# A change to a kernel

A Trainium2 kernel in raw Bass. Each change is traced through the code before it is run; then its result is given, and at the end why.

## The inputs

From the reference program:

~~~python
D_MODEL = 1024
BATCH = 1
SEQ = 256
DEPTH = 2
CTX_LEN = 256
GRID_W = 64
N_BRANCH = 3
BRANCH_W = D_MODEL // 2
RET_HEADS = 4
RET_DK = BRANCH_W // RET_HEADS
DIFF_HEADS = 4
DIFF_DV = BRANCH_W // DIFF_HEADS
DIFF_DQK = DIFF_DV // 2
MLP_GROUPS = 4
MLP_GW = BRANCH_W // MLP_GROUPS
CHUNK = 128
RET_CHUNK = 128
Q_BLOCK = 128
ROPE_BASE = 10000.0
EPS = 1e-6
KV_SIZES = (BRANCH_W, BRANCH_W, BRANCH_W, BRANCH_W)
REST_SIZES = (BRANCH_W,) * 7 + (N_BRANCH * D_MODEL,)
IN_SIZES = KV_SIZES + REST_SIZES
KV_COLS = 4 * BRANCH_W
IN_COLS = KV_COLS + 7 * BRANCH_W + N_BRANCH * D_MODEL
HEAD_DIM = 64
SB_HEADS = 8
FOX_HEADS = 8
DSA_HEADS = 8
DSA_KV_HEADS = 2
DSA_GROUP = DSA_HEADS // DSA_KV_HEADS
IDX_HEADS = 4
IDX_DIM = 64
BRANCH_WIDTH = SB_HEADS * HEAD_DIM
D_FF = 4 * D_MODEL
ROPE_THETA = 500000.0
ROT_DIM = HEAD_DIM // 4
TOPK_MAX = 256
NORM_EPS = 1e-6
COL_TOTAL = sum(COL_SIZES)
COL_SPLITS = tuple(sum(COL_SIZES[:i + 1]) for i in range(len(COL_SIZES) - 1))
def setup_inputs(seed=0):
    out = dict(first_inputs(seed))
    for name, value in second_inputs(seed + 1).items():
        if name != "x":
            out[name + "_2"] = value
    return out
def setup_inputs(seed=0):
    import zlib
    import numpy as np
    out = dict(_drawn_inputs(seed))
    spreads = {}
    factors = {'diff_lambda_k': 4.013, 'g_mix_2': 2.68, 'g_final_2': 2.712}
    for name, (base, spread) in spreads.items():
        noise = np.random.default_rng([zlib.crc32(name.encode()), seed]).standard_normal(out[name].shape)
        drawn = base * np.exp(spread * noise) if base else spread * noise
        out[name] = jnp.asarray(drawn.astype(out[name].dtype))
    for name, factor in factors.items():
        out[name] = (out[name] * factor).astype(out[name].dtype)
    return out
~~~

## The kernel

This version passes the check below. Parts that the changes do not touch are left out, as marked.

~~~python
import math
from contextlib import ExitStack, contextmanager
import numpy as np
import concourse.bass as bass
from concourse import mybir
F32, F32R, BF16, I32 = mybir.dt.float32, mybir.dt.float32r, mybir.dt.bfloat16, mybir.dt.int32
ACT, ALU, AX = mybir.ActivationFunctionType, mybir.AluOpType, mybir.AxisListType
P = 128
D = 1024
S = 256
TT = S // P
KT = D // P
CH = 512
SLAB_K = 2
MODZ, MODW, MODN = 8, 3, 256
SLOTS = 4
DEPTH = 2
W = 512
# ... lines 19 to 21 left out
H1, DK1 = 4, 128
H2, DH = 8, 64
# ... lines 24 to 30 left out
QA, KA, VA, QB, KB, VB, FL, QC, KC, VC, QI, KI, WI, GL = np.cumsum(
    [0, W, W, W, W, W, W, NF, W, 128, 128, 256, 64, NI]).tolist()
IN2 = GL + 3 * D
RK, RV, DKc, DV, RQ, RG, DQ, DG, MU, MV, MG = (i * W for i in range(11))
# ... lines 35 to 53 left out
def constants():
    p = np.arange(P)
    tok = np.arange(S, dtype=np.float32)
    rows, cols = (np.arange(S) // 64).astype(np.float32), (np.arange(S) % 64).astype(np.float32)
# ... lines 58 to 72 left out
    parts = dict(
        ident=np.eye(P, dtype=np.float32), rope_r=angles(DK1), rope_d=angles(DH), reach=reach,
# ... lines 75 to 99 left out
def build(nc, g, out):
# ... lines 101 to 110 left out
    with ExitStack() as ctx:
# ... lines 112 to 131 left out
        hhi = sb("hhi", [P, KT, S], F32R)
        hlo = sb("hlo", [P, KT, S], F32R)
        tb = place["at"]
        tT = sb("tT", [P, 4, H1, S])
# ... lines 136 to 151 left out
        normed = sb_at("normed", [P, TT, D], F32, place["o"] + D * 4)
        cb = place["at"]
        state = sb("state", [P, H1, 2, DK1])
        cdkT = sb("cdkT", [P, H1, S])
# ... lines 156 to 179 left out
        ident, later, every, upto = cst["ident"], cst["later"], cst["every"], cst["upto"]
# ... lines 181 to 228 left out
        g_banks = ctx.enter_context(nc.psum_tensor("G", [P, 4, CH], F32))
        a_banks = ctx.enter_context(nc.psum_tensor("A", [P, 4, CH], F32))
        G = [g_banks[:, i] for i in range(4)]
        A = [a_banks[:, i] for i in range(4)]
# ... lines 233 to 243 left out
        mod_used, mod_copied = sem("mod_used"), sem("mod_copied")
        gate_ready = sem("gate_ready")
# ... lines 246 to 253 left out
        projected, evacuated, out_projected, out_evacuated = (sem(n) for n in (
            "projected", "evacuated", "out_projected", "out_evacuated"))
        mod_turned, modT_ready = sem("mod_turned"), sem("modT_ready")
        ws_turned, wsT_ready = sem("ws_turned"), sem("wsT_ready")
# ... lines 258 to 265 left out
        roped, turned, turned_copied = sem("roped"), sem("turned"), sem("turned_copied")
        state_v, state_sum, state_copied = sem("state_v"), sem("state_sum"), sem("state_copied")
# ... lines 268 to 300 left out
        def _(sp):
            w = Tally(sp)
            def slab(mat, row, col, slot, n=CH):
                sp.wait_ge(lo_ready, w(lo_ready))
                src = mat[bass.ds(row, SLAB_K * P), bass.ds(col, n)].rearrange("(k p) n -> p k n", p=P)
                sp.dma_start(raw[:, slot, :, 0:n], src).then_inc(raw_full[slot], 16)
            def chunk(mat, row, col, n=CH):
                for s in range(SLOTS):
                    slab(mat, row + s * SLAB_K * P, col, s, n)
# ... lines 310 to 313 left out
            def mod_slab():
# ... lines 315 to 318 left out
                src = flat["w_mod"][l * D + q * SLAB_K * P:l * D + (q + 1) * SLAB_K * P, c * CH:(c + 1) * CH]
                src = src.rearrange("(k p) n -> p k n", p=P)
                if i < 4 * SLOTS:
                    if i >= MODZ:
                        sp.wait_ge(mod_used, w(mod_used))
                    sp.dma_start(modz[:, i % MODZ], src).then_inc(modz_full[i % MODZ], 16)
                else:
# ... lines 326 to 329 left out
                    sp.dma_start(modw[:, i % MODW], src).then_inc(modw_full[i % MODW], 16)
# ... lines 331 to 333 left out
            def merge(wb, wo, row_b, row_o):
                for u in range(6):
                    for s in range(2):
                        slab(wb, row_b + (u % 3) * W + s * SLAB_K * P, (u // 3) * CH, 2 * (u % 2) + s)
                for s0 in (0, 2):
                    for n in range(D // CH):
                        for s in range(2):
                            slab(wo, row_o + (s0 + s) * SLAB_K * P, n * CH, 2 * n + s)
            for n, (is_x, l, full) in enumerate(PASSES):
                if full:
                    beside = (range(3, 3 + 6 * SLOTS), range(3 + 2 * SLOTS, 3 + 4 * SLOTS), (), ())[n]
                    for c, col in enumerate([RK, RQ, DKc, DQ, RV, DV] + LATE):
                        for s in range(SLOTS):
                            slab(flat["w_in"], l * D + s * SLAB_K * P, col, s)
                            if c * SLOTS + s in beside:
                                mod_slab()
                    for c in range(3 * D // CH):
                        chunk(flat["w_in"], l * D, MG + W + c * CH)
                else:
                    with w.loop(4, {lo_ready.name: SLOTS}) as i:
                        chunk(flat["w_in"], l * D, i * CH)
                if full:
                    merge(flat["w_branch_out"], flat["w_out"], l * 3 * W, l * D)
            for l in range(DEPTH):
                for col, n in FIRST:
                    chunk(flat["w_in_2"], l * D, col, n)
                with w.loop(5, {lo_ready.name: SLOTS}) as i:
                    chunk(flat["w_in_2"], l * D, i * CH)
                chunk(flat["w_in_2"], l * D, VB)
                with w.loop(6, {lo_ready.name: SLOTS}) as i:
                    chunk(flat["w_in_2"], l * D, i * CH + GL)
                merge(flat["w_branch_2"], flat["w_out_2"], l * 3 * W, l * D)
                def down(row):
                    for n in range(D // CH):
                        for s in range(2):
                            slab(flat["w_down_2"], row + s * SLAB_K * P, n * CH, 2 * n + s)
                chunk(flat["w_up_2"], l * D, 0)
                with w.loop(FF // CH - 1, {lo_ready.name: 2 * SLOTS}) as i:
                    chunk(flat["w_up_2"], l * D, i * CH + CH)
                    down(l * FF + i * CH)
                down(l * FF + FF - CH)
            for t in range(TT):
                for c in range(D // CH):
                    cols = slice(c * CH, (c + 1) * CH)
                    sp.wait_ge(out_ready, w(out_ready))
                    sp.dma_start(out[0][t * P:(t + 1) * P, cols], x[:, t, cols]).then_inc(out_stored, 16)
# ... lines 380 to 388 left out
        @block.scalar
        def _(act):
            w = Tally(act)
            def link(ins):
                ins.then_inc(act_step, 1)
                act.wait_ge(act_step, w(act_step))
# ... lines 395 to 411 stand in the diff
                split(SLOTS - 1)
            def late_slab(n, dst, banks, scale=None, func=ACT.Copy):
                c, s = divmod(n, SLOTS)
                if s < SLOTS - 1:
                    act.wait_ge(weights_used, w(weights_used))
                else:
                    for t in range(TT):
                        act.wait_ge(late_projected, w(late_projected))
                        act.activation(dst[c][t], banks[t][:], func, scale=1.0 if scale is None else scale[t])\
# ... lines 421 to 425 left out
            def columns(dst, c):
                return [dst[:, t, bass.ds(c, CH)] for t in range(TT)]
            def norm(src):
                for t in range(TT):
                    ins = act.activation(junk[:], src[:, t], ACT.Square, accum_out=ss[:, t:t + 1])
                    link(ins)
                act.activation(rms[:, 0:TT], ss[:, 0:TT], ACT.Sqrt, bias=eps[:], scale=1.0 / D).then_inc(rms_ready, 1)
            def turned_high(scale, shift, banks=HB):
                for q in range(4):
                    act.wait_ge(h_turned, w(h_turned))
                    for k in range(2 * q, 2 * q + 2):
                        part = banks[q][:, (k % 2) * S:(k % 2 + 1) * S]
                        if shift is None:
                            ins = act.activation(hhi[:, k], part, ACT.Copy, scale=scale(k))
                        else:
                            ins = act.activation(hhi[:, k], part, ACT.Identity, scale=scale(k), bias=shift(k))
                    ins.then_inc(h_high, 1)
            def copy_turned(dsts, scales):
                for n, (dst, scale) in enumerate(zip(dsts, scales)):
                    act.wait_ge(turned, w(turned))
                    act.activation(dst, A[n % 4][:, 0:dst.shape[-1]], ACT.Copy, scale=scale).then_inc(turned_copied, 1)
            def split_high(dsts, bank=0):
                for n, dst in enumerate(dsts, bank):
                    act.wait_ge(split_turned, w(split_turned))
                    act.activation(dst, A[n % 4][:], ACT.Copy).then_inc(split_hi, 1)
            def two_kt(buf, n=KT):
                return [buf[:, 2 * q:2 * q + 2, :].rearrange("p k s -> p (k s)") for q in range(n // 2)]
            def square_sum(src, t, n):
                part = ss[:, 2 * n + t:2 * n + t + 1]
                act.activation(junk[:, n * CH:(n + 1) * CH], src, ACT.Square, accum_out=part).then_inc(squared, 1)
                act.wait_ge(squared, w(squared))
                if n == 0:
                    act.activation(dev[:, t:t + 1], part, ACT.Identity, scale=1.0 / D, bias=eps[:]).then_inc(dev_ready, 1)
                else:
                    act.wait_ge(dev_ready, w(dev_ready))
                    act.activation(rms[:, t:t + 1], part, ACT.Sqrt, scale=1.0 / D, bias=dev[:, t:t + 1]).then_inc(rms_ready, 1)
# ... lines 462 to 466 left out
            def merge(more, in_first, final=False, beside=None, first=0):
                for u in range(first, 6):
                    branch(u)
                    if u == 4:
                        split_high(two_kt(hhi)[0:2])
                    if beside is not None:
                        beside(u)
                for s in range(SLOTS):
                    if s == 2:
                        split_high(two_kt(hhi)[2:4], 2)
                    act.wait_ge(weights_used, w(weights_used))
                    split(s)
                if final:
                    for c in range(D // CH):
                        act.wait_ge(gate_spread, w(gate_spread))
                        act.activation(gate_row[:, c * CH:(c + 1) * CH], A[c][:], ACT.Copy).then_inc(gate_copied, 1)
# ... lines 483 to 495 left out
                for n in range(D // CH):
                    act.wait_ge(weights_used, w(weights_used))
                    split(2 * n)
                    for t in range(TT):
                        act.wait_ge(projected, w(projected))
                        act.activation(oproj[:, t, n * CH:(n + 1) * CH], G[2 * n + t][:], ACT.Copy).then_inc(out_evacuated, 1)
# ... lines 502 to 517 left out
            def mod_copy(bank, dst):
                act.wait_ge(mod_used, w(mod_used, SLOTS))
                act.activation(dst, bank[:, 0:MODN], ACT.Copy).then_inc(mod_copied, 1)
            def setup_rest():
                act.wait_ge(lg_ready, w(lg_ready))
                act.activation(lgt[:, 2], lgt[:, 1], ACT.Exp, scale=-1.0).then_inc(lg_exp, 1)
# ... lines 524 to 527 left out
            for n, (is_x, l, full) in enumerate(PASSES):
# ... lines 529 to 540 left out
                a = 0 if is_x else 1
# ... lines 542 to 547 left out
                def decays(heads, l):
                    for h in heads:
                        if h >= 2:
                            act.wait_ge(decay_built, w(decay_built))
                        act.activation(e[:, h % 2, 0], dists[l][0], ACT.Exp, scale=lg[:, l, 0, h:h + 1])
                        act.activation(e[:, h % 2, 1], dists[l][1], ACT.Exp, scale=lg[:, l, 1, h:h + 1]).then_inc(decay_exp, 1)
                if is_x:
                    pass_by(0)
                else:
                    evacuate(0, columns(z, RK), ACT.Copy)
                if n == 0:
                    mod_copy(A[2], moddrop[:, 0])
                def reach(l):
                    for a in range(4):
                        for d in range(2):
# ... lines 563 to 568 stand in the diff
                if n == 0:
                    act.wait_ge(lg_ready, w(lg_ready))
                    act.wait_ge(tables_in, w(tables_in, 16 * N_TABLE[l]))
                    decays((0, 1), l)
                if is_x:
                    pass_by(1)
                else:
                    evacuate(1, columns(z, RQ if full else RV), ACT.Copy)
                if n == 0:
# ... lines 578 to 581 left out
                    copy_ws()
# ... lines 583 to 587 left out
                def copy_states():
                    for h in range(H1):
                        act.wait_ge(state_sum, w(state_sum))
                        act.activation(state[:, h].rearrange("p d n -> p (d n)"), A[h % 4][:, 0:2 * DK1], ACT.Copy,
                                       scale=DK1 ** -0.5).then_inc(state_copied, 1)
                if is_x:
                    pass_by(0)
                else:
                    evacuate(0, columns(z, DKc), ACT.Copy)
                if n == 0:
                    mod_copy(A[2], modkept[0])
                if n == 1:
                    mod_copy(A[0], modkept[4])
                if n == 2:
                    act.wait_ge(x_updated, w(x_updated))
                    norm(x)
                    copy_states()
                    decays((2, 3), l)
# ... lines 606 to 640 stand in the diff
                    late_slab(i, late_dst, G[2:4])
                m = H1 * TT
                nk = 2 * S if is_x else S
                late = 2 * (H1 + 1)
                for i in range(m + 2):
                    if i >= 2:
                        h, t = divmod(i - 2, TT)
                        act.wait_ge(diff_out, w(diff_out))
                        act.activation(o[:, 2, t, h * P:(h + 1) * P], G[i % 2][:, 0:P], ACT.Copy).then_inc(diff_read, 1)
                        act.activation(rtmp[:, 2 + t, h * P:(h + 1) * P], G[i % 2][:, 0:P], ACT.Square,
                                       accum_out=ss[:, 8 + t * H1 + h:9 + t * H1 + h]).then_inc(diff_read, 1)
# ... lines 652 to 663 left out
                    if 1 <= i <= m:
                        j = i - 1
                        act.wait_ge(diff_turned, w(diff_turned))
                        act.activation(aT[:, j % 2, 0:nk], A[2 * (j % 2)][:, 0:nk], ACT.Copy).then_inc(diff_aT, 1)
# ... lines 668 to 676 left out
                act.activation(rms[:], ss[:], ACT.Sqrt, bias=eps[:], scale=1.0 / P).then_inc(rms_ready, 1)
                act.wait_ge(late_evacuated, w(late_evacuated, len(LATE) * TT))
                late_slab(late, late_dst, G[2:4])
                for i, c in enumerate((RG, DG, MG)):
# ... lines 681 to 696 left out
                def beside_merge(u):
# ... lines 698 to 701 left out
                    if u == 2 and n < 2:
                        norm(cx if is_x else x)
# ... lines 704 to 717 left out
            def layer(l):
# ... lines 719 to 724 left out
                scale = [rstd[:, t:t + 1] for t in range(TT)]
                for n, (col, width) in enumerate(FIRST):
                    evacuate(n % 2, [z2[:, t, col:col + width] for t in range(TT)], ACT.Copy, scale)
                with w.loop(2, pair_counts(2)) as i:
                    for p in (1, 0):
                        evacuate(p, columns(z2, i * (2 * CH) + (1 - p) * CH), ACT.Copy, scale)
# ... lines 731 to 738 left out
                act.activation(fg[:, 1], fg[:, 1], ACT.Exp, scale=-1.0).then_inc(forget_exp, 1)
# ... lines 740 to 743 left out
                for i in range(STEPS + 2):
                    if 1 <= i <= STEPS:
# ... lines 746 to 750 left out
                        else:
                            act.wait_ge(sm_turned, w(sm_turned))
                            act.activation(own[:, 1], bank[:, :, 0:3 * P], ACT.Copy).then_inc(sm_copied, 1)
# ... lines 754 to 768 left out
                    if i >= 2 and i % 2 == 1:
                        grp, q = divmod((i - 2) // 2, 2)
                        act.wait_ge(heads_out, w(heads_out))
                        act.activation(two_kt(ohi[:, grp], 4)[q], OUT[q][:], ACT.Copy).then_inc(split_hi, 1)
# ... lines 773 to 790 left out
                def relu(j):
                    for t in range(TT):
                        act.wait_ge(projected, w(projected))
                        act.activation(frelu[:, t], UP[j % 2][t][:], ACT.Relu, scale=scale[t]).then_inc(ff_relu, 1)
# ... lines 795 to 808 left out
                def squared_high(j, high=uhi):
                    for n, dst in enumerate(two_kt(high, 4)):
                        act.wait_ge(split_turned, w(split_turned))
                        act.activation(dst, UP[j % 2][n][:], ACT.Copy).then_inc(split_hi, 1)
# ... lines 813 to 840 left out
        def _(dve):
# ... lines 842 to 845 left out
            def norm(src):
                dve.wait_ge(rms_ready, w(rms_ready))
                link(dve.reciprocal(rstd[:, 0:TT], rms[:, 0:TT]))
                for t in range(TT):
                    dve.tensor_scalar(normed[:, t], src[:, t], rstd[:, t:t + 1], None, ALU.mult).then_inc(norm_ready, 1)
# ... lines 851 to 878 left out
            def last_residual(src):
                for t in range(TT):
# ... lines 881 to 888 left out
                    for c in range(D // CH):
                        cols = slice(c * CH, (c + 1) * CH)
# ... lines 891 to 894 left out
            def residual(src):
                for c in range(D // CH):
                    dve.wait_ge(gate_spread, w(gate_spread))
                    cols = slice(c * CH, (c + 1) * CH)
# ... lines 899 to 903 left out
                for c in range(D // CH):
                    for t, bank in enumerate((A[2 + c], A[c])):
                        cols = slice(c * CH, (c + 1) * CH)
# ... lines 907 to 982 left out
            src = ang[:, 1]
            for c in turn:
                link(dve.scalar_tensor_tensor(ang[:, 2], ang[:, 3], -c, src, ALU.mult, ALU.add))
                src = ang[:, 2]
# ... lines 987 to 991 left out
            for n, (is_x, l, full) in enumerate(PASSES):
# ... lines 993 to 996 left out
                a = 0 if is_x else 1
# ... lines 998 to 1006 left out
                def state_values():
                    dve.wait_ge(reach_ready, w(reach_ready))
                    for h in range(H1):
                        if h >= 2 and full:
                            dve.wait_ge(state_sum, w(state_sum))
                        for t in range(TT):
                            dst = e[:, h % 2, t] if full else z[:, h // 2, (RQ, DQ)[h % 2]:(RQ, DQ)[h % 2] + W].rearrange(
                                "p (t n) -> p t n", t=TT)[:, t]
                            for d in range(2):
                                ins = dve.tensor_scalar(dst[:, d * DK1:(d + 1) * DK1],
                                                        z[:, t, RV + h * DK1:RV + (h + 1) * DK1],
                                                        reachv[:, 2 * t, d, h:h + 1], None, ALU.mult)
                        ins.then_inc(state_v, 1)
                    dve.wait_ge(state_sum, w(state_sum, 2 if full else H1))
                if n == 2:
                    residual(x)
                    dve.wait_ge(evacuated, w(evacuated, 4 * TT))
# ... lines 1024 to 1026 left out
                    dve.wait_ge(evacuated, w(evacuated, 2 * TT))
                    continue
                if n == 0:
                    dve.wait_ge(tables_in, w(tables_in, 16 * N_TABLE[l]))
                    decays(range(H1), l)
                if n == 0:
                    dve.wait_ge(mod_turned, w(mod_turned))
                    gate_rows(A[1], 0, l).then_inc(gate_ready, 1)
                    dve.wait_ge(gate_ready, w(gate_ready))
                dve.wait_ge(evacuated, w(evacuated, 2 * TT))
                if is_x:
                    for c, (col, heads, table) in enumerate(((RK, H1, rope_r), (RQ, H1, rope_r), (DKc, 2 * H1, rope_d),
                                                             (DQ, 2 * H1, rope_d))):
# ... lines 1040 to 1050 left out
                            dve.tensor_tensor(v[:, t, :, 1], x2, s1, ALU.add).then_inc(rope_done, 1)
                        dve.wait_ge(rope_done, w(rope_done, TT))
                    if n == 1:
                        dve.wait_ge(mod_turned, w(mod_turned))
                        shift_scale(A[2], 1).then_inc(modT_ready, 1)
                        gate_rows(A[2], 2 * KT, 1).then_inc(gate_ready, 1)
                        dve.wait_ge(modT_ready, w(modT_ready))
# ... lines 1058 to 1065 stand in the diff
                        dve.tensor_tensor(e[:, i % 2, 0], A[i % 2][:], decay[:, i], ALU.mult).then_inc(ret_weights, 1)
                    if i >= 1:
                        h = i - 1
                        if is_x:
                            dve.wait_ge(ret_cross, w(ret_cross))
                            cross = A[2 + h % 2][:].rearrange("p (t d n) -> p t d n", t=TT, d=2)
                            for t in range(TT):
# ... lines 1073 to 1083 left out
                        if is_x:
# ... lines 1085 to 1088 left out
                def squares(b, at):
                    ob = o[:, b].rearrange("p t (h n) -> p (t h) n", h=H1)
                    sq = rtmp[:].rearrange("p a n -> p (a n)")[:, 0:TT * W].rearrange("p (q n) -> p q n", q=TT * H1)
                    link(dve.tensor_tensor(sq, ob, ob, ALU.mult))
                    return dve.tensor_reduce(ss[:, at:at + 8], sq, AX.X, ALU.add)
                dve.wait_ge(ret_read, w(ret_read, H1))
                m = H1 * TT
                nk = 2 * S if is_x else S
# ... lines 1097 to 1130 left out
                for b, at in ((0, 0), (2, 8)):
                    ob = o[:, b].rearrange("p t (h n) -> p (t h) n", h=H1)
# ... lines 1133 to 1135 left out
                for t in range(TT):
                    dve.wait_ge(mlp_mixed, w(mlp_mixed))
                    for b in range(4):
                        cols = slice(MU + b * P, MU + (b + 1) * P)
                        ins = dve.scalar_tensor_tensor(o[:, 1, t, b * P:(b + 1) * P], A[t][:, b * P:(b + 1) * P],
                                                       bs[:, l, b:b + 1], z[:, t, cols], ALU.add, ALU.mult)
# ... lines 1142 to 1158 left out
            def layer(l):
                turned_low(lambda k: gT[:, 0, bass.ds(l, 1), k], None, HB_DOWN if l else HB_OUT)
                token_scale()
                dve.wait_ge(evacuated, w(evacuated, 2 * TT + 3 * TT))
# ... lines 1163 to 1186 left out
                dve.wait_ge(evacuated, w(evacuated, 5 * TT))
# ... lines 1188 to 1243 left out
                for t in range(TT):
                    for c in range(D // CH):
                        dve.wait_ge(out_projected, w(out_projected))
                        cols = slice(c * CH, (c + 1) * CH)
# ... lines 1248 to 1257 left out
                def squared_low(j, high=uhi, low=ulo):
                    for n, (hi, lo) in enumerate(zip(two_kt(high, 4), two_kt(low, 4))):
# ... lines 1260 to 1269 left out
                for t in range(TT):
                    for n in range(D // CH):
                        dve.wait_ge(ff_done, w(ff_done))
                        cols = slice(n * CH, (n + 1) * CH)
                        ins = dve.tensor_tensor(x[:, t, cols], x[:, t, cols], DOWN[n][t][:], ALU.add)
# ... lines 1275 to 1280 left out
            def final(t):
# ... lines 1282 to 1285 left out
                for c in range(D // CH):
                    cols = slice(c * CH, (c + 1) * CH)
                    dve.scalar_tensor_tensor(x[:, t, cols], x[:, t, cols], rstd[:, t:t + 1], gfin[:, cols], ALU.mult, ALU.mult)\
# ... lines 1289 to 1292 left out
        def _(pe):
# ... lines 1294 to 1298 left out
            def slab(banks, hi, lo, s, n=CH, tiles=TT, ready=projected, fresh=False, slot=None, free=None):
                pe.wait_ge(lo_ready, w(lo_ready))
                if fresh:
                    pe.wait_ge(h_split, w(h_split))
                for t in range(tiles):
                    if free is not None:
                        pe.wait_ge(free, w(free))
                    for kk in range(SLAB_K):
                        k = s * SLAB_K + kk
                        cols = slice(t * P, (t + 1) * P)
                        ins = product(banks[t][:, 0:n], hi[:, k, cols], lo[:, k, cols], s if slot is None else slot, kk, n,
                                      k == 0, k == KT - 1)
                    if s == SLOTS - 1:
                        ins.then_inc(ready, 1)
                if s < SLOTS - 1:
                    ins.then_inc(weights_used, 1)
            def chunk(banks, hi, lo, n=CH, free=None, tiles=TT, ready=projected, fresh=False):
                for s in range(SLOTS):
                    if s == 0 and free is not None:
                        pe.wait_ge(free, w(free, tiles))
                    slab(banks, hi, lo, s, n, tiles, ready, fresh)
            def late_slab(n, banks):
                c, s = divmod(n, SLOTS)
                slab(banks, hhi, hlo, s, ready=late_projected, free=late_evacuated if s == 0 and c > 0 else None)
            def turn_heads(blocks):
                count = (len(blocks) + 1) // 2
                for n in range(count):
                    if n >= 4:
                        pe.wait_ge(turned_copied, w(turned_copied))
                    for b, blk in enumerate(blocks[2 * n:2 * n + 2]):
                        for t in range(TT):
                            ins = pe.transpose(A[n % 4][:, b * S + t * P:b * S + (t + 1) * P], blk(t), ident)
                    ins.then_inc(turned, 1)
                pe.wait_ge(turned_copied, w(turned_copied, min(count, 4)))
            def turn_split(srcs, bank=0, settle=True):
                count = len(srcs) // 2
                for n in range(bank, bank + count):
                    if n >= 4:
                        pe.wait_ge(split_lo, w(split_lo))
                    for b in range(2):
                        for t in range(TT):
                            ins = pe.transpose(A[n % 4][:, b * S + t * P:b * S + (t + 1) * P], srcs[2 * (n - bank) + b](t),
                                               ident)
# ... lines 1342 to 1351 stand in the diff
                            ins = pe.transpose(HB[q][:, b * S + t * P:b * S + (t + 1) * P], src[:, t, k * P:(k + 1) * P], ident)
                    ins.then_inc(h_turned, 1)
            def turn_by_token(src, banks):
                for t in range(TT):
                    pe.wait_ge(x_updated, w(x_updated))
                    for q in range(4):
                        for b in range(2):
                            k = 2 * q + b
                            ins = pe.transpose(banks[q][:, b * S + t * P:b * S + (t + 1) * P], src[:, t, k * P:(k + 1) * P], ident)
                        if t == TT - 1:
                            ins.then_inc(h_turned, 1)
            def close_by_token(banks, hi, lo, k0, ready, split_waits=False):
                for t in range(TT):
                    for n in range(D // CH):
                        for s in range(2):
# ... lines 1367 to 1370 left out
                            for kk in range(SLAB_K):
                                k = k0 + s * SLAB_K + kk
                                cols = slice(t * P, (t + 1) * P)
                                ins = product(banks[n][t][:], hi[:, k, cols], lo[:, k, cols], 2 * n + s, kk, CH,
# ... lines 1375 to 1377 left out
                            elif t == TT - 1:
                                ins.then_inc(weights_used, 1)
            def pair_counts(n):
                return {lo_ready.name: SLOTS * n, evacuated.name: TT * n}
# ... lines 1382 to 1385 left out
            def mod_slab(bank):
                i = mods["n"]
                mods["n"] += 1
                ring, full, size = (modz, modz_full, MODZ) if i < 4 * SLOTS else (modw, modw_full, MODW)
                q = i % SLOTS
                pe.wait_ge(full[i % size], w(full[i % size], 16))
# ... lines 1392 to 1398 left out
            def mod_turn(bank, at, src, last=True):
                for b in range(CH // P):
                    h, j = divmod(b, 2)
                    ins = pe.matmul(bank[:, at + 2 * b:at + 2 * b + 2], src[:, j * P:(j + 1) * P], pick[:, h],
# ... lines 1403 to 1405 left out
            def branch(u):
                b = u % 3
                for s in range(2):
                    slot = 2 * (u % 2) + s
                    pe.wait_ge(lo_ready, w(lo_ready))
                    for t in range(TT):
                        if s == 0 and u >= 2:
                            pe.wait_ge(merged, w(merged))
                        for kk in range(SLAB_K):
                            k = s * SLAB_K + kk
                            cols = slice(t * P, (t + 1) * P)
                            ins = product(G[2 * (u % 2) + t][:], ohi[:, b, k, cols], olo[:, b, k, cols], slot, kk, CH,
# ... lines 1418 to 1422 left out
            def merge(ready, y, gate=None, late_bank=False, first=0):
# ... lines 1424 to 1433 left out
                for s in range(2):
                    slab(G[0:2], hhi, hlo, s)
                if gate is not None:
                    for c in range(D // CH):
                        for b in range(CH // P):
                            ins = pe.matmul(A[c][:, b * P:(b + 1) * P], gate[:, c * (CH // P) + b].to_broadcast([P, P]), ident,
# ... lines 1440 to 1443 left out
                for s in range(2):
                    slab(G[2:4], hhi, hlo, s, slot=2 + s)
                pe.wait_ge(split_lo, w(split_lo, 2))
                if ready is out_projected:
                    close_by_token([G[0:2], G[2:4]], hhi, hlo, 4, ready)
                    return
                for n in range(D // CH):
                    for s in range(2):
                        slab(G[2 * n:2 * n + 2], hhi, hlo, 2 + s, ready=ready, slot=2 * n + s)
            pe.wait_ge(lo_ready, w(lo_ready, SLOTS))
            for n, (is_x, l, full) in enumerate(PASSES):
                if n == 0:
                    pe.wait_ge(silu_c, w(silu_c))
                    for c in range(4):
                        if c == 3:
                            pe.wait_ge(consts_in, w(consts_in, 16 * N_CONST))
                            pe.wait_ge(norm_ready, w(norm_ready, TT))
                            turn_tokens(normed)
                        for s in range(SLOTS):
                            mod_slab((A[0], A[1], G[0], G[1])[c])
                    for c in range(4):
                        pe.wait_ge(mod_copied, w(mod_copied))
# ... lines 1466 to 1472 stand in the diff
                    for s in range(SLOTS):
                        slab(G[2 * c:2 * c + 2], hhi, hlo, s, fresh=c == 0, ready=rope_in if is_x else projected)
                        if n == 0:
                            mod_slab(A[2 + c])
                def turn_ws():
                    pe.wait_ge(tables_in, w(tables_in, 16 * N_TABLE[l]))
                    for b in range(4):
                        ins = pe.transpose(A[0][:, b * P:(b + 1) * P], wsins[l][:, b], ident)
                    ins.then_inc(ws_turned, 1)
                if n == 0:
                    turn_ws()
                    for c in range(2):
                        pe.wait_ge(mod_copied, w(mod_copied))
                        mod_turn(A[1], 8 * c, moddrop[:, c], c == 1)
                def sum_states():
                    for h in range(H1):
                        pe.wait_ge(state_v, w(state_v))
                        for t in range(TT):
                            values = e[:, h % 2, t, 0:2 * DK1] if full else z[:, h // 2, (RQ, DQ)[h % 2]:(RQ, DQ)[h % 2] + W].rearrange(
                                "p (t n) -> p t n", t=TT)[:, t]
# ... lines 1493 to 1504 stand in the diff
                        pe.wait_ge(rope_done, w(rope_done, TT))
                        if n == 1 and c == 0:
                            pe.wait_ge(x_updated, w(x_updated))
                        for s in range(SLOTS):
# ... lines 1509 to 1516 stand in the diff
                    for c in range(4):
                        pe.wait_ge(evacuated, w(evacuated, TT))
                        if c >= 2:
                            pe.wait_ge(mod_copied, w(mod_copied))
# ... lines 1521 to 1545 stand in the diff
                            pe.wait_ge(ret_read, w(ret_read))
                        for j in range(TT):
                            ins = pe.matmul(A[i % 2][:, j * S:(j + 1) * S], rkT[:, i, j * P:(j + 1) * P], rqT[:, i],
                                            start=True, stop=True)
                        ins.then_inc(ret_scores, 1)
                        if is_x:
                            for t in range(TT):
# ... lines 1553 to 1558 stand in the diff
                        h = i - 1
                        pe.wait_ge(ret_weights, w(ret_weights))
                        for t in range(TT):
                            for j in range(TT):
                                ins = pe.matmul(A[h % 2][:, t * P:(t + 1) * P], e[:, h % 2, 0, j * S + t * P:j * S + (t + 1) * P],
                                                z[:, j, RV + h * DK1:RV + (h + 1) * DK1], start=j == 0, stop=j == TT - 1)
                        ins.then_inc(ret_out, 1)
                pe.wait_ge(ret_read, w(ret_read, 2))
                m = H1 * TT
                late = 2 * (H1 + 1)
                for i in range(m + 1):
                    if i < m:
                        h, t = divmod(i, TT)
                        for b in range(2):
                            half_p = slice(b * DH, (b + 1) * DH)
                            bank = A[2 * (i % 2) + b]
                            keys = [cdkT, dkT] if is_x else [dkT]
                            for c, kT in enumerate(keys):
# ... lines 1577 to 1582 left out
                    if i >= 1:
                        j = i - 1
                        h = j // TT
                        nb = 4 if is_x else 2
                        pe.wait_ge(diff_mixed, w(diff_mixed))
                        for b in range(nb):
                            ins = pe.transpose(A[2 * (j % 2)][:, b * P:(b + 1) * P], e[:, j % 2, 0, b * P:(b + 1) * P], ident)
# ... lines 1590 to 1595 left out
                        for b in range(nb):
                            val = cdv[:, b] if is_x and b < TT else z[:, b % TT, DV:DV + W]
# ... lines 1598 to 1615 left out
                merge(out_projected if n == 3 else projected, lambda t, k: z[:, t, Y_HOMES[k // 4] + k % 4 * P:Y_HOMES[k // 4] + (k % 4 + 1) * P],
                      modG[:, l, :, 0:1] if is_x else modG[:, l, :, 1:2], True)
# ... lines 1618 to 1620 left out
            def layer(l):
                turn_by_token(x, HB_DOWN if l else HB_OUT)
                pe.sem_inc(evacuated, 2 * TT)
                for n, (col, width) in enumerate(FIRST):
                    chunk(G[2 * (n % 2):2 * (n % 2) + 2], hhi, hlo, width, free=evacuated, fresh=n == 0)
                with w.loop(2, pair_counts(2)) as i:
                    for p in (1, 0):
                        chunk(G[2 * p:2 * p + 2], hhi, hlo, free=evacuated)
                chunk(G[2:4], hhi, hlo, free=evacuated)
                pe.wait_ge(evacuated, w(evacuated, 2 * TT))
# ... lines 1631 to 1633 left out
                blocks = [head_block(c, n) for c in (QA, KA, QB, KB, QC) for n in range(4)]
                blocks += [head_block(QI, n) for n in range(2)] + [lambda t, n=n: dup[:, t, n] for n in range(3)]
                turn_heads(blocks)
                qa, ka, qb, kb, qc, qi = (t2[:, 4 * a:4 * a + 4] for a in range(6))
                kc, ki = t2[:, 22:24], t2[:, 24]
                def rows(h):
                    return slice((h % 2) * DH, (h % 2 + 1) * DH)
# ... lines 1641 to 1748 left out
                def down(n, first):
                    for s in range(2):
# ... lines 1751 to 1753 left out
                        for t in range(TT):
                            for kk in range(SLAB_K):
                                k = s * SLAB_K + kk
                                cols = slice(t * P, (t + 1) * P)
# ... lines 1758 to 1797 left out
~~~

## The check

Each version is built for the chip and then run in the instruction-level simulator with its race detector on. The run must end, and the outputs must be finite and agree with the reference within bounds. A version can fail by a data race, a semaphore race, a deadlock, NaN or inf, wrong values, a read of memory that it has not written, or a refusal by the build. The simulator fills memory that was never written with NaN and refuses most reads of bytes that still belong to an earlier tile. The race detector takes semaphore waits and drains, with what follows from them, as order. Queue order serves between TensorE's matmuls and transposes, except in the row-tile case below; on another engine it does not order a compute instruction's write after an earlier compute instruction's read, whatever the distance. It also counts as data races, when nothing orders them, two engines on one PSUM bank and 32-partition quadrant, reads included; two matmuls from different row tiles of one tiling mode into one bank and quadrant; and two Pool instructions in which different Q7 cores both read or both write the same 16 partitions, the cores being counted from each operand's start partition. A wait on an engine's compute instruction covers its earlier compute instructions. Most reads of SBUF or PSUM bytes last written under another tensor's name are refused, padding included.

## Change 1, to the kernel above

~~~diff
--- before.py
+++ after.py
@@ -395,17 +395,21 @@
             def split(slot):
                 act.wait_ge(raw_full[slot], w(raw_full[slot], 16))
                 act.activation(whi[:, slot], raw[:, slot], ACT.Copy).then_inc(hi_ready, 1)
-            def split_chunk_but_last():
+            def split_chunk_but_last(beside=None):
                 for s in range(SLOTS - 1):
                     act.wait_ge(weights_used, w(weights_used))
                     split(s)
-            def evacuate(p, dst, func, scale=None):
-                split_chunk_but_last()
+                    if beside is not None:
+                        beside(s)
+            def evacuate(p, dst, func, scale=None, beside=None):
+                split_chunk_but_last(beside)
                 for t in range(TT):
                     act.wait_ge(projected, w(projected))
                     act.activation(dst[t], G[2 * p + t][:, 0:dst[t].shape[-1]], func, scale=1.0 if scale is None else scale[t])\
                        .then_inc(evacuated, 1)
                 split(SLOTS - 1)
+                if beside is not None:
+                    beside(SLOTS - 1)
             def pass_by(p):
                 split_chunk_but_last()
                 act.wait_ge(rope_in, w(rope_in, TT))
@@ -563,6 +567,23 @@
                             ins = act.activation(reachv[:, a, d], lg[:, l, d], ACT.Exp,
                                                  scale=cst["reach"][:, 2 * a + d:2 * a + d + 1])
                     ins.then_inc(reach_ready, 1)
+                heads_dst = [(tT[:, a, 2 * b:2 * b + 2], DH ** -0.5 if a == 3 else 1.0) for a in range(4) for b in range(2)]
+                def copy_heads(g):
+                    act.wait_ge(turned, w(turned))
+                    dst, scale = heads_dst[g]
+                    act.activation(dst.rearrange("p h s -> p (h s)"), A[g % 2][:], ACT.Copy, scale=scale).then_inc(turned_copied, 1)
+                def beside_rv(s):
+                    copy_heads(s)
+                def beside_dv(s):
+                    for g in ((4,), (5,), (6, 7), ())[s]:
+                        copy_heads(g)
+                def beside_ctx_dv(s):
+                    if s == 0:
+                        copy_ws()
+                    elif s < SLOTS - 1:
+                        act.wait_ge(turned, w(turned))
+                        act.activation(cdkT[:, 2 * s - 2:2 * s].rearrange("p h s -> p (h s)"), A[s][:], ACT.Copy)\
+                           .then_inc(turned_copied, 1)
                 def copy_ws():
                     act.wait_ge(ws_turned, w(ws_turned))
                     act.activation(wsT[:].rearrange("p a i -> p (a i)"), A[0][:], ACT.Copy).then_inc(wsT_ready, 1)
@@ -606,35 +627,30 @@
                 if is_x:
                     pass_by(1)
                 else:
-                    evacuate(1, columns(z, DQ if full else DV), ACT.Copy)
+                    evacuate(1, columns(z, DQ if full else DV), ACT.Copy, beside=None if full else beside_ctx_dv)
                 if n == 0:
                     mod_copy(A[3], modkept[1])
                 if n == 1:
                     mod_copy(A[1], modkept[5])
                 if full:
-                    evacuate(0, columns(z, RV), ACT.Copy)
+                    evacuate(0, columns(z, RV), ACT.Copy, beside=beside_rv)
                     if n == 0:
                         mod_copy(A[2], modkept[2])
-                    evacuate(1, columns(z, DV), ACT.Copy)
+                    evacuate(1, columns(z, DV), ACT.Copy, beside=beside_dv)
                     if n == 0:
                         mod_copy(A[3], modkept[3])
                 late_dst = [columns(z, c) for c in LATE + GATE_HOMES]
-                if full:
-                    copy_turned([tT[:, a, 2 * b:2 * b + 2].rearrange("p h s -> p (h s)") for a in range(4) for b in range(2)],
-                                [1.0] * 6 + [DH ** -0.5] * 2)
-                else:
-                    copy_turned([cdkT[:, 2 * b:2 * b + 2].rearrange("p h s -> p (h s)") for b in range(2)], [1.0] * 2)
                 if not is_x:
                     if full:
                         act.wait_ge(turned_copied, w(turned_copied, 8))
                         act.activation(cdkT[:].rearrange("p h s -> p (h s)"), tT[:, 2].rearrange("p h s -> p (h s)"), ACT.Copy)
+                    act.wait_ge(evacuated, w(evacuated, (8 if full else 10) * TT))
                     for t in range(TT):
                         act.activation(cdv[:, t], z[:, t, DV:DV + W], ACT.Copy).then_inc(turned_copied, 1)
                     if full:
                         copy_states()
                     else:
                         act.wait_ge(decay_built, w(decay_built, 2))
-                        copy_ws()
                 if not full:
                     continue
                 for i in range(2 * (H1 + 1)):
@@ -1058,8 +1074,9 @@
                         dve.wait_ge(gate_ready, w(gate_ready))
                     dve.wait_ge(evacuated, w(evacuated, 2 * TT))
                 else:
-                    dve.wait_ge(evacuated, w(evacuated, 6 * TT))
+                    dve.wait_ge(evacuated, w(evacuated, 5 * TT))
                     state_values()
+                    dve.wait_ge(evacuated, w(evacuated, TT))
                 for i in range(H1 + 1):
                     if i < H1:
                         dve.wait_ge(ret_scores, w(ret_scores))
@@ -1342,10 +1359,10 @@
                     ins.then_inc(split_turned, 1)
                 if settle:
                     pe.wait_ge(split_lo, w(split_lo, min(count, 4)))
-            def turn_tokens(src, half_ready=None):
+            def turn_tokens(src, read=0):
                 for q in range(4):
-                    if half_ready is not None and q % 2 == 0:
-                        pe.wait_ge(half_ready, w(half_ready))
+                    if read and q == 2:
+                        pe.wait_ge(evacuated, w(evacuated, read))
                     for b in range(2):
                         k = 2 * q + b
                         for t in range(TT):
@@ -1466,7 +1483,7 @@
                         mod_turn(A[0], 8 * c, modrow[:, c], c == 3)
                 else:
                     pe.wait_ge(norm_ready, w(norm_ready, TT))
-                    turn_tokens(normed)
+                    turn_tokens(normed, 2 * TT if n == 3 else 0)
                 pe.sem_inc(evacuated, 2 * TT)
                 for c in range(2):
                     pe.wait_ge(evacuated, w(evacuated, TT))
@@ -1493,12 +1510,43 @@
                             ins = pe.matmul(A[h][:, 0:2 * DK1], z[:, t, RK + h * DK1:RK + (h + 1) * DK1],
                                             values, start=t == 0, stop=t == TT - 1)
                         ins.then_inc(state_sum, 1)
+                def turn_group(bank, blocks):
+                    for b, (c, h) in enumerate(blocks):
+                        for t in range(TT):
+                            ins = pe.transpose(bank[:, b * S + t * P:b * S + (t + 1) * P], z[:, t, c + h * P:c + (h + 1) * P], ident)
+                    ins.then_inc(turned, 1)
+                def head_group(g):
+                    if g >= 2:
+                        pe.wait_ge(turned_copied, w(turned_copied))
+                    c = (RK, RQ, DKc, DQ)[g // 2]
+                    turn_group(A[g % 2], [(c, g % 2 * 2), (c, g % 2 * 2 + 1)])
+                def beside_values(c, s):
+                    if c == 2:
+                        if s == 0 and n == 0:
+                            pe.wait_ge(wsT_ready, w(wsT_ready))
+                            pe.wait_ge(gate_ready, w(gate_ready))
+                        if s == 0 and n == 1:
+                            pe.wait_ge(mod_copied, w(mod_copied, 2))
+                        head_group(s)
+                    if c == 3:
+                        for g in ((4,), (5,), (6, 7), ())[s]:
+                            head_group(g)
                 if n == 2:
                     chunk(G[0:2], hhi, hlo, free=evacuated)
                     pe.wait_ge(x_updated, w(x_updated))
                     sum_states()
-                    chunk(G[2:4], hhi, hlo, free=evacuated)
-                    pe.wait_ge(state_copied, w(state_copied, H1))
+                    pe.wait_ge(evacuated, w(evacuated, TT))
+                    for s in range(SLOTS):
+                        slab(G[2:4], hhi, hlo, s)
+                        if s == 0:
+                            pe.wait_ge(state_copied, w(state_copied, H1))
+                            turn_ws()
+                        elif s < SLOTS - 1:
+                            turn_group(A[s], [(DKc, 2 * s - 2), (DKc, 2 * s - 1)])
+                    pe.wait_ge(wsT_ready, w(wsT_ready))
+                    pe.wait_ge(turned_copied, w(turned_copied, 2))
+                    w(turned_copied, TT)
+                    continue
                 elif is_x:
                     for c in range(4):
                         banks = G[2 * (c % 2):2 * (c % 2) + 2]
@@ -1509,8 +1557,8 @@
                             slab(banks, hhi, hlo, s, ready=rope_in if c < 2 else projected)
                             if n == 1 and c < 2:
                                 mod_slab(A[c])
+                            beside_values(c, s)
                             if n == 1 and c == 2 and s == 1:
-                                pe.wait_ge(mod_copied, w(mod_copied, 2))
                                 for b in range(6):
                                     mod_turn(A[2], 8 * b, modkept[b], b == 5)
                 else:
@@ -1521,25 +1569,17 @@
                         for s in range(SLOTS):
                             slab(G[2 * (c % 2):2 * (c % 2) + 2], hhi, hlo, s)
                             mod_slab(A[2 + c % 2])
-                pe.wait_ge(evacuated, w(evacuated, 2 * TT))
-                if n < 2:
+                            beside_values(c, s)
+                if n == 1:
                     pe.wait_ge(gate_ready, w(gate_ready))
                 if n == 0:
                     pe.wait_ge(mod_copied, w(mod_copied, 2))
-                    pe.wait_ge(wsT_ready, w(wsT_ready))
-                cols = (RK, RQ, DKc, DQ) if full else (DKc,)
-                turn_heads([lambda t, c=c, h=h: z[:, t, c + h * P:c + (h + 1) * P] for c in cols for h in range(H1)])
                 rkT, rqT, dkT, dqT = (tT[:, a] for a in range(4))
+                pe.wait_ge(turned_copied, w(turned_copied, 2))
                 if n == 0:
                     sum_states()
                     pe.wait_ge(state_copied, w(state_copied, H1))
-                if n == 2:
-                    turn_ws()
-                    pe.wait_ge(wsT_ready, w(wsT_ready))
-                if not is_x:
-                    pe.wait_ge(turned_copied, w(turned_copied, TT))
-                if not full:
-                    continue
+                    w(turned_copied, TT)
                 for i in range(H1 + 1):
                     if i < H1:
                         if i >= 2:
@@ -1553,6 +1593,8 @@
                                 ins = pe.matmul(A[2 + i % 2][:, t * S:(t + 1) * S], rqT[:, i, t * P:(t + 1) * P],
                                                 state[:, i].rearrange("p d n -> p (d n)"), start=True, stop=True)
                             ins.then_inc(ret_cross, 1)
+                    if i == 0:
+                        pe.wait_ge(evacuated, w(evacuated, 2 * TT))
                     for b in range(2):
                         late_slab(2 * i + b, G[2:4])
                     if i >= 1:
~~~

### Trace

1. Hunks, in order.
   - ACT `split_chunk_but_last`/`evacuate`: gain a `beside` callback, run after each `split`.
   - ACT helpers: `copy_heads(g)` reads `A[g % 2]`, writes `tT` and increments `turned_copied`. `beside_ctx_dv` reads `A[0]`, `A[1]`, `A[2]` and writes `wsT`, `cdkT`.
   - ACT pass body: `copy_turned` and the late `copy_ws` are removed, and an `evacuated` wait is added before `cdv`.
   - DVE: the 6·TT wait becomes 5·TT, `state_values()`, then TT.
   - PE `turn_tokens`: optional `evacuated` wait at q == 2, used at n == 3.
   - PE: new `turn_group`, `head_group`, `beside_values`. Pass 2 is rewritten, the waits for `wsT_ready`, `gate_ready`, `mod_copied` move, and the 2·TT wait moves into the retention loop.

2. The printed branches give the passes. n=0 is context and full, n=1 is x, n=2 is context and not full, n=3 is x. PE counts `evacuated` in n=0 as 2·TT from its own `pe.sem_inc`, then RK, RQ, DKc, DQ, RV, DV, which is 8·TT. It waits 2·TT in the first loop, 4·TT in the c loop and 2·TT at `if i == 0`. The sum agrees.

3. Are the sources of the head transposes ready in n=0? The wait at c=0 covers RK, c=1 RQ, c=2 DKc, c=3 DQ. Groups 0..3 (RK, RQ) run in c=2, and groups 4..7 (DKc, DQ) in c=3, so every source precedes its transpose. In x passes the same places hold `rope_done, TT`. DVE increments it on the last rope write of each tile, which covers its earlier writes.

4. Are banks A[0] and A[1] reused safely? Groups 0 and 1 take them first. In n=0 `wsT_ready` frees A[0], and `gate_ready` frees A[1] from DVE's `gate_rows(A[1], 0, l)`. In n=1 `mod_copied` by 2 comes before group 0, and ACT makes `modkept[4]` and `modkept[5]` before the RV evacuation. Group g ≥ 2 waits for g−1 copies, so copy g−2 is done. Group 7 waits for copies 0..5, and the final 2 brings the total to 8. `mod_slab` uses A[2] and A[3] at c=2,3 of n=0, and the n=1 `mod_turn` uses A[2]; they share no bank with the heads.

5. Can this interleaving deadlock? In RV, ACT does split(0), copy 0, split(1), copy 1, split(2), copy 2, evacuation, split(3), copy 3. PE does slab 0, group 0, slab 1, group 1, slab 2, group 2, slab 3, group 3. Group 2 needs copy 0, group 3 needs copy 1, and `projected` is raised at slab 3, before group 3. In DV, group 4 follows slab 0 and needs copy 2; group 5 needs copy 3; groups 6 and 7 need copies 4 and 5. ACT copies 6 and 7 after split(2), while slab 3's weights were split by the RV evacuation. No cycle appears.

6. The DMA side could close one. SP issues mod m after raw slab m+3, behind a ring of three. The raw slab ACT splits after slab j is j+4, issued behind mod j, which needs PE past mod j−3. For head group 2, after mod 18, copy 0 needs raw 20 and hence mod 13. For group 5, after mod 21, copy 3 needs raw 23 and mod 16. All lie behind PE already.

7. DVE in n=0 has waited 2·TT, and 5·TT more reaches 7·TT, the RV evacuation. It then writes `e`. Might its own `decays` reads of `e` still be open? `dve.wait_ge(gate_ready, ...)` waits on a later DVE instruction and covers them. At h=2 DVE stops for `state_sum`, which PE raises after the DV chunk. Nothing printed in that chunk needs DVE. `sum_states` uses A[0..3], freed by the eight turned copies and `mod_copied` by 2. The weights' lo half is made in lines left out, but DVE was held until DV was evacuated in the old order too.

8. The tally skip `w(turned_copied, TT)` in n=0 follows the `state_copied` wait. ACT does `cdv` before `copy_states`, so those two increments have landed. ACT's own `turned_copied` by 8 precedes its read of `tT[:, 2]`. Its rewrite of `tT` in n=1 waits for PE's `turned`, itself behind that `state_copied`. The write after read is ordered.

9. Pass 2 on PE waits 2·TT, then TT in `chunk`, then TT: this reaches RV, not DKc. Does `turn_group(A[1], [(DKc, 0), (DKc, 1)])` read DKc too early? Before it stands `pe.wait_ge(state_copied, w(state_copied, H1))`, and ACT runs `copy_states()` after `evacuate(0, columns(z, DKc), ...)`. A wait on an ACT compute instruction covers its earlier compute instructions, so DKc is written. The same wait frees A[0..3]. G[2:4] was freed by RV's evacuation.

10. ACT pairs with this: s=0 copies ws from A[0], s=1 copies A[1] to `cdkT[:, 0:2]`, s=2 copies A[2] to `cdkT[:, 2:4]`. PE issues ws, then groups at A[1] and A[2]. PE waits for both. Old readers of `cdkT` and `wsT` are earlier PE instructions covered by `turned` and `ws_turned`.

11. ACT waits 8·TT in n=0, then 10·TT in n=2. The x pass contributes 2·TT from PE plus RV and DV, 4·TT; n=2 contributes 2·TT plus four columns, 6·TT. The sum is 10·TT, so the DV read is ordered and not over-waited.

12. PE leaves pass 2 with DKc and DV, 2·TT, still unwaited and `cdv` skipped. In n=3 `turn_tokens(normed, 2 * TT ...)` waits at q == 2, before `pe.sem_inc(evacuated, 2 * TT)`, so the two incrementers stay ordered. But q=0,1 write HB[0] and HB[1] first. Are those G[2], G[3], still being read by ACT? HB's definition is left out. In n=0 `turn_tokens` runs beside sums in A[0], A[1], G[0], G[1], which suggests A[2], A[3], G[2], G[3]. If the A pair comes first, A[2] is freed by `turned_copied` and A[3] by `state_copied`. The position of the wait fits that order, but the printed code does not prove it.

13. The skipped `cdv` copies: group 2 in n=3 waits for a `turned_copied` value beyond the skip, before any read of `cdv`. ACT's new write of `z` DV follows `projected` from PE after that wait. DVE's rope follows n=3's `h_high`, issued by ACT after `cdv`.

14. In the retention loop of n=1, the first cross product writes A[2] after `gate_ready`. In every full pass `late_slab` writes G[2:4] after the 2·TT wait, and `z` RV is read at i=1, after it. The new copies are ACT reads of PSUM into SBUF, and the transposes write 512 fp32 columns, one bank, as the Trainium skill's PSUM page allows. No operand is illegal.

15. Weighing: counts, banks and orders close wherever lines are printed. The riskiest new access is the DKc transpose of pass 2 without an `evacuated` wait; `pe.wait_ge(state_copied, w(state_copied, H1))` closes it. The remaining doubt is the order of the HB banks and any aliasing of `tT` in left-out lines; a fault there would be a data race. The forecast is that the version should pass.

Verdict before the run: it passes the check (chance of passing: 77 in 100).

### Result

The version passed the check. It also gave the right result on a Trainium2 chip.

## Why change 1 passed

A near version failed with a data race:

~~~text
RaceCondition: Single-core race (core 0)
READ(z_54) without proper synchronization with prior op WRITE(z_54) which is Activation instruction #96, but this READ is only synchronized with Activation instructions through #95.
Prior Instruction I-1530 : ACT Activation wait:S[projected]>=11 out=[dt.float32@z_54_set+1536:[[11264, 128], [1, 512]]] in=[dt.float32@G_set+1024:[[2048, 128], [1, 512]], 0, 1, 0] func=ActivationFunctionType.Copy  update:S[evacuated]++1
Current Instruction I-1539 : ACT Activation out=[dt.float32@cdv_86_set:[[1024, 128], [1, 512]]] in=[dt.float32@z_54_set+1536:[[11264, 128], [1, 512]], 0, 1, 0] func=ActivationFunctionType.Copy  update:S[turned_copied]++1
~~~

From that version to this one:

~~~diff
--- before.py
+++ after.py
@@ -645,4 +645,5 @@
                         act.wait_ge(turned_copied, w(turned_copied, 8))
                         act.activation(cdkT[:].rearrange("p h s -> p (h s)"), tT[:, 2].rearrange("p h s -> p (h s)"), ACT.Copy)
+                    act.wait_ge(evacuated, w(evacuated, (8 if full else 10) * TT))
                     for t in range(TT):
                         act.activation(cdv[:, t], z[:, t, DV:DV + W], ACT.Copy).then_inc(turned_copied, 1)
~~~

The copies moved beside the value chunks could most easily have broken the read of DV into `cdv`. Before the change, PE ran `pe.wait_ge(evacuated, w(evacuated, 2 * TT))` ahead of `turn_heads`. ACT's later waits on `turned` therefore also covered its own DV writes. The change removes that wait there and places `turned` before the last slab of DV. In pass 0, `turned_copied` reaches 8 with copies 6 and 7, made after `split(2)` and before DV is evacuated.

The near version shows the gap. I-1530 waits for `S[projected]>=11`, the first tile of the sixth column group, and writes `z_54_set+1536`, which is DV. I-1539 reads it into `cdv` while synchronized only through #95, and the write is #96. The added `act.wait_ge(evacuated, w(evacuated, (8 if full else 10) * TT))` closes this. It counts 16 increments for pass 0, then 8 for pass 1 plus 12 for pass 2, which is 20. The deciding rule comes from the message: issue order on ACT does not order a read after its own write. The VectorE page reports stale same-engine reads for one ScalarE case, an accumulator output used as the next `scale`; for this copy on a chip without the wait, not run.

The trace in hindsight. The forecast was right. Step 11 decided it: 8·TT in pass 0 and 4·TT plus 6·TT before the pass 2 read, recounted as right. It gave the count and the ordering, but not that the removed PE wait had protected the read before. Step 12 guessed the order of the HB banks, step 6 the mod ring's waits, and step 7 left the lo half to unseen lines. The pass shows no race or hang from them in this run, though the definitions stay unprinted.

To carry over. When transposes and their copies move ahead of a chunk's evacuation, check each later read on the evacuating engine of the data it wrote itself: the wait that used to cover the write may have sat on another engine, before the moved work.
